# A change to a kernel

A Trainium2 kernel in raw Bass. Each change is traced through the code before it is run; then its result is given, and at the end why.

## The inputs

From the reference program:

~~~python
D_MODEL = 1024
BATCH = 1
SEQ = 512
DEPTH = 2
GRID_W = 64
CTX_LEN = 256
HEAD_DIM = 64
NA_HEADS = 4
NA_WIN_R = 8
NA_WIN_C = 16
ML_HEADS = 4
ML_CONV = 3
ML_CHUNK = 128
MLA_HEADS = 8
MLA_NOPE = 64
MLA_ROPE = 32
MLA_V = 64
Q_LORA = 384
KV_LORA = 256
NA_W = NA_HEADS * HEAD_DIM
ML_W = ML_HEADS * HEAD_DIM
MLA_W = MLA_HEADS * MLA_V
D_MIX = NA_W + ML_W + MLA_W
D_FF = -(-8 * D_MODEL // (3 * 256)) * 256
ROPE_BASE = 10000.0
EPS = 1e-6
Q_BLOCK = 128
NA_SCALE = HEAD_DIM ** -0.5
MLA_SCALE = (MLA_NOPE + MLA_ROPE) ** -0.5
IN_SPLITS = (NA_W, NA_W, NA_W, ML_W, ML_W, ML_W, ML_W, 4 * ML_HEADS, Q_LORA, KV_LORA, MLA_ROPE)
IN_OFFSETS = tuple(sum(IN_SPLITS[:i + 1]) for i in range(len(IN_SPLITS) - 1))
D_IN = sum(IN_SPLITS)
kernel_name = 'hybrid_na_mlstm_mla_dit_block'
_drawn_inputs = setup_inputs
def setup_inputs(seed: int = 0) -> dict:
    key = jax.random.key(seed)
    ks = jax.random.split(key, 24)
    D = D_MODEL
    def nrm(k, shape, s):
        return jax.random.normal(k, shape, jnp.float32) * s
    lin = jnp.linspace(3.0, 6.0, ML_HEADS, dtype=jnp.float32)
    zer = jnp.zeros((ML_HEADS,), jnp.float32)
    gate_base = jnp.concatenate([zer, lin, zer, lin])[None, :]
    return {
        'x': nrm(ks[0], (BATCH, SEQ, D), 1.0),
        'c': nrm(ks[1], (BATCH, D), 1.0),
        'ctx': nrm(ks[2], (BATCH, CTX_LEN, D), 1.0),
        'c_ctx': nrm(ks[3], (D,), 1.0),
        'w_mod': nrm(ks[4], (DEPTH, D, 6 * D), 0.5 * D ** -0.5),
        'b_mod': nrm(ks[5], (DEPTH, 6 * D), 0.02),
        'g_mix': 1.0 + nrm(ks[6], (DEPTH, D), 0.05),
        'g_ffn': 1.0 + nrm(ks[7], (DEPTH, D), 0.05),
        'w_in': nrm(ks[8], (DEPTH, D, D_IN), D ** -0.5),
        'b_gate': gate_base + nrm(ks[9], (DEPTH, 4 * ML_HEADS), 0.1),
        'na_qk_gain': 1.0 + nrm(ks[10], (DEPTH, 2, HEAD_DIM), 0.05),
        'na_rpb': nrm(ks[11], (DEPTH, NA_HEADS, 2 * NA_WIN_R - 1, 2 * NA_WIN_C - 1), 0.2),
        'ml_conv_w': nrm(ks[12], (DEPTH, ML_CONV, 2 * ML_W), ML_CONV ** -0.5),
        'ml_conv_b': nrm(ks[13], (DEPTH, 2 * ML_W), 0.02),
        'ml_head_gain': 1.0 + nrm(ks[14], (DEPTH, ML_HEADS, HEAD_DIM), 0.05),
        'mla_gq': 1.0 + nrm(ks[15], (DEPTH, Q_LORA), 0.05),
        'mla_gkv': 1.0 + nrm(ks[16], (DEPTH, KV_LORA), 0.05),
        'w_uq': nrm(ks[17], (DEPTH, Q_LORA, MLA_HEADS * (MLA_NOPE + MLA_ROPE)), Q_LORA ** -0.5),
        'w_ukv': nrm(ks[18], (DEPTH, KV_LORA, MLA_HEADS * (MLA_NOPE + MLA_V)), KV_LORA ** -0.5),
        'mla_qk_gain': 1.0 + nrm(ks[19], (DEPTH, 2, MLA_NOPE + MLA_ROPE), 0.05),
        'w_out': nrm(ks[20], (DEPTH, D_MIX, D), D_MIX ** -0.5),
        'w_ffn_in': nrm(ks[21], (DEPTH, D, 2 * D_FF), D ** -0.5),
        'w_ffn_out': nrm(ks[22], (DEPTH, D_FF, D), D_FF ** -0.5),
    }
def setup_inputs(seed=0):
    import zlib
    import numpy as np
    out = dict(_drawn_inputs(seed))
    spreads = {}
    factors = {'g_mix': 6.633,
     'na_qk_gain': 8.0,
     'na_rpb': 8.0,
     'ml_conv_b': 36.826,
     'ml_head_gain': 8.0,
     'mla_gq': 8.0,
     'mla_gkv': 8.0,
     'mla_qk_gain': 8.0}
    for name, (base, spread) in spreads.items():
        noise = np.random.default_rng([zlib.crc32(name.encode()), seed]).standard_normal(out[name].shape)
        drawn = base * np.exp(spread * noise) if base else spread * noise
        out[name] = __import__('jax').numpy.asarray(drawn.astype(out[name].dtype))
    for name, factor in factors.items():
        out[name] = (out[name] * factor).astype(out[name].dtype)
    return out
~~~

## The kernel

This version passes the check below. Parts that the changes do not touch are left out, as marked.

~~~python
import concourse.bass as bass
from concourse import mybir
from contextlib import ExitStack
import numpy as np
D_MODEL, SEQ, CTX_LEN, DEPTH = 1024, 512, 256, 2
TOK = CTX_LEN + SEQ
GRID_W, HEAD_DIM = 64, 64
NA_HEADS, NA_WIN_R, NA_WIN_C = 4, 8, 16
ML_HEADS, ML_CHUNK = 4, 128
MLA_HEADS, NOPE, ROPE, V_DIM = 8, 64, 32, 64
QK_DIM = NOPE + ROPE
Q_LORA, KV_LORA = 384, 256
# ... lines 13 to 15 left out
P = 128
KT = D_MODEL // P
TT = TOK // P
CT = CTX_LEN // P
# ... lines 20 to 23 left out
NA_X = 3
NA_QC, NA_G0, NA_VAR = (0, 16, 32, 48), (0, 1, 3, 4), (0, 1, 1, 2)
# ... lines 26 to 31 left out
NA_V, NA_QK, NA_OUT = 0, 2, 6
# ... lines 33 to 40 left out
for _n in FF_GROUPS:
    FF_IN.append(_u)
    FF_OUT.append(_u + 2 * _n)
# ... lines 44 to 56 left out
C_GMIX, C_GFFN, C_BMOD = 0, 8, 16
C_NAQ, C_NAK = 64, 66
# ... lines 59 to 63 left out
NCOL = 95
def psum_pair(ps, n):
    return ps[:, 1024 * n + 256:1024 * n + 1024]
def build(nc, x_t, c_t, w_mod, w_stream, cols, rpb, c_f32, c_rope, c_gate, c_dir, out):
# ... lines 68 to 70 left out
    with es:
        def sb(name, shape, dt=fp32, stack=es):
            return stack.enter_context(nc.sbuf_tensor(name, shape, dt))
        def sem(name):
            return es.enter_context(nc.semaphore(name))
# ... lines 76 to 79 left out
        psum = es.enter_context(nc.psum_tensor("psum", [P, 8 * 512], fp32))
        def bank(n):
            return psum[:, 512 * n:512 * n + 512]
        def head_bank(at):
            return bank(at)[:, 0:256] if at < 4 else bank(6 + at % 2)[:, 256 * (at % 2):256 * (at % 2) + 256]
        def bias_bank(l, g):
            return bank((6 if l else 4) + g % 2)
        def turned_values(n):
# ... lines 88 to 93 stand in the diff
            with ExitStack() as s:
                return fn(lambda name, shape, dt=fp32: sb(name, shape, dt, s))
        def norm_scope(a):
            d = dict(sq=a("n_sq", [P, 2, TOK]), t=a("n_t", [P, 2, TOK]))
            d["wm0"] = a("wm0", [P, HEAD_SLOTS, KT, 512])
            a("bias_front", [P, 2560])
            d["r"] = a("n_r", [P, TOK])
            return d
        def ring_scope(a):
# ... lines 103 to 109 stand in the diff
            with ExitStack() as s:
                d["vt"] = sb("navt", [P, 2, TOK], fp32, s)
            with ExitStack() as s:
                d.update(sq=sb("nasq", [P, TOK], fp32, s), r=sb("nar", [P, TOK], fp32, s), t=sb("nat", [P, TOK], fp32, s),
                         mask=sb("namask", [P, NA_X, 256], fp32, s))
            d.update(pthi=a("napthi", [P, 2, 4, 256], fp32r), s2=a("nas2", [P, 2, 512]),
                     bias=a("nabias", [P, 1 + NA_X * NA_HEADS, 256]))
# ... lines 117 to 124 left out
        def ml_scope(a):
            d = dict(qk1=a("mlqk1", [P, 2, TOK]), osig=a("mlosig", [P, 2, TOK]),
# ... lines 127 to 131 left out
            d.update(st=a("mlst", [P, 2, TT - 1, 2, 65]), zero=a("mlzero", [P, 65]),
# ... lines 133 to 143 left out
        def ma_scope(a):
            d = dict(cqhi=a("cqhi", [P, 3, TOK], fp32r), cqlo=a("cqlo", [P, 3, TOK], fp32r),
                     ckhi=a("ckhi", [P, 2, TOK], fp32r), cklo=a("cklo", [P, 2, TOK], fp32r),
                     sqk=a("masqk", [P, TOK]), sqq=a("masqq", [P, TOK]), kr=a("krraw", [P, TOK]),
                     qhi=a("maqhi", [P, 2, TOK], fp32r), qlo=a("maqlo", [P, 2, TOK], fp32r),
                     khi=a("makhi", [P, 2, TOK], fp32r), klo=a("maklo", [P, 2, TOK], fp32r),
# ... lines 150 to 153 left out
        def ff_scope(a):
            return dict(uhi=a("uhi", [P, 8, TOK], fp32r), ulo=a("ulo", [P, 8, TOK], fp32r), macc=a("ffmacc", [P, 2, 2, 256]),
                        sa=a("ffsa", [P, 2, TOK]), uf=a("ffuf", [P, 2, TOK]))
        RNG, NRM, NA, ML, MA, FF = (scope(f) for f in (ring_scope, norm_scope, na_scope, ml_scope, ma_scope, ff_scope))
# ... lines 158 to 168 left out
        lc = sb("lc", [P, DEPTH, NCOL])
# ... lines 170 to 193 left out
        act_chain, dve_chain = sem("act_chain"), sem("dve_chain")
# ... lines 195 to 197 left out
        r_done, t_done, h_hi, h_lo = sem("r_done"), sem("t_done"), sem("h_hi"), sem("h_lo")
        s_ps, s_nmx, s_exp, s_rs, s_sc = (sem(x) for x in ("scores", "negmax", "exps", "inv_rowsum", "probs_scaled"))
# ... lines 200 to 206 left out
        sq2, rs2 = sem("head_squares"), sem("head_rsqrt")
        nak_x, nav_x, nav_t, nav_lo = (sem(x) for x in ("na_keys_x", "na_values_out", "na_values_turned", "na_values_lo"))
        bias_ps, bias_ev, o_ps = sem("bias_ps"), sem("bias_ev"), sem("o_ps")
# ... lines 210 to 241 left out
        def att_plan():
            plan, s, b = {}, 0, 0
            for l in range(DEPTH):
                for pr in range(NA_HEADS // 2):
                    steps = []
# ... lines 247 to 253 left out
        PLAN = att_plan()
        def queries(x, kind, t):
            at = P * t if kind == "c" else CTX_LEN + P * t
            return x[:, at:at + P]
        def query_order(x, e):
            return x[:, CTX_LEN:].rearrange("p (t m c e) -> p e m t c", t=4, m=4, c=16, e=2)[:, e]
        def grid_order(x, e):
            return x[:, CTX_LEN:].rearrange("p (m e t c) -> p e m t c", m=4, e=2, t=4)[:, e]
# ... lines 262 to 269 left out
        def NAQK(l, pr, part):
            return 3 * (2 * l + pr) + ("q", "kx", "kc").index(part) + 1
# ... lines 272 to 306 left out
        def latent_input(j, full):
            src = ML["raw"][:, j, :] if j < 4 else ML["raw2"][:, 0, :]
            n, hi_, lo_ = (j, MA["ckhi"], MA["cklo"]) if j < 2 else (j - 2, MA["cqhi"], MA["cqlo"])
# ... lines 310 to 327 left out
        def lead_fills(full):
            two = range(2 if full else 1)
# ... lines 330 to 386 left out
        def _(sp):
# ... lines 388 to 392 left out
            sp.dma_start(lc[:, :, :], cols).then_inc(cols_in, 16)
# ... lines 394 to 409 left out
            for n in range(0, MOD_HEAD, 2):
# ... lines 411 to 413 left out
                for half in range(2):
                    sp.dma_start(NRM["wm0"][:, HEAD_SLOT[c], 4 * half:4 * half + 4, :],
                                 w_mod[0, c, :, 4 * half:4 * half + 4, :]).then_inc(mod0_in[c], 16)
# ... lines 417 to 461 left out
        def _(act):
            A = nc.scalar.activation
            chain, hi_next, nph, smalls = [0], [0], [0], [0]
            def seq(ins):
                chain[0] += 1
                ins.then_inc(act_chain, 1)
                act.wait_ge(act_chain, chain[0])
# ... lines 469 to 499 left out
            def square_of(l, which, full, k):
                n0, q0 = 16 * l + 8 * which, 0 if full else CTX_LEN
                if k >= 2:
                    act.wait_ge(sq_used, n0 + k - 1)
                A(norm_bufs(l, which)[0][:, k % 2, q0:], xres[:, k, q0:], ACT.Square).then_inc(sq_done, 1)
            def norm_phase(l, which, full):
                exp_ln_table()
                n0 = 16 * l + 8 * which
                q0 = 0 if full else CTX_LEN
# ... lines 509 to 519 left out
                rsqrt_of(NRM["r"][:, q0:], psum_pair(psum, 3)[:, q0:], 1.0 / D_MODEL).then_inc(r_done, 1)
# ... lines 521 to 529 left out
                for k in range(KT):
# ... lines 531 to 533 left out
                    rr = ranges(full)
                    for r0, r1 in rr:
                        ins = A(hhi[:, k, r0:r1], tb[:, k % 2, r0:r1], ACT.Identity,
                                bias=mods[:, l, 24 * which + k, cls(r0):cls(r0) + 1])
# ... lines 538 to 540 left out
            def na_inputs(l, full):
                u, q0 = u0(l, NA_QK), 0 if full else CTX_LEN
# ... lines 543 to 564 left out
                A(NA["sq"][:, q0:], psum_pair(psum, 2)[:, q0:], ACT.Square).then_inc(sq2, 1)
# ... lines 566 to 568 left out
                act.wait_ge(ev_ps, NAQK(l, 0, "q"))
                rsqrt_of(NA["r"][:, q0:], psum_pair(psum, 0 if l else 1)[:, q0:], 1.0 / HEAD_DIM).then_inc(rs2, 1)
# ... lines 571 to 574 left out
                A(NA["ks"][:, 0, CTX_LEN:], psum_pair(psum, 3)[:, CTX_LEN:], ACT.Square).then_inc(sq2, 1)
                act.wait_ge(w_used, u + 2)
                A(NA["ks"][:, 0, 0:CTX_LEN], psum_pair(psum, 3)[:, 0:CTX_LEN], ACT.Square).then_inc(sq2, 1)
                for part, cs in NAK_PARTS:
                    act.wait_ge(ev_ps, NAQK(l, 0, part))
                    rsqrt_of(NA["ks"][:, 1, cs], psum_pair(psum, 1)[:, cs], 1.0 / HEAD_DIM).then_inc(rs2, 1)
                his(u + 4)
            def na_pair(l, pr, full):
                u, q0 = u0(l, NA_QK) + 2 * pr, 0 if full else CTX_LEN
                act.wait_ge(w_used, u + 1)
                his(u + 3)
                A(NA["sq"][:, q0:], psum_pair(psum, 2)[:, q0:], ACT.Square).then_inc(sq2, 1)
                act.wait_ge(nak_x, 2 * l + pr + 1)
                A(NA["ks"][:, 0, CTX_LEN:], psum_pair(psum, 3)[:, CTX_LEN:], ACT.Square).then_inc(sq2, 1)
                act.wait_ge(ev_ps, NAQK(l, pr, "q"))
                rsqrt_of(NA["r"][:, q0:], psum_pair(psum, 0)[:, q0:], 1.0 / HEAD_DIM).then_inc(rs2, 1)
                act.wait_ge(w_used, u + 2)
                A(NA["ks"][:, 0, 0:CTX_LEN], psum_pair(psum, 3)[:, 0:CTX_LEN], ACT.Square).then_inc(sq2, 1)
                for part, cs in NAK_PARTS:
                    act.wait_ge(ev_ps, NAQK(l, pr, part))
                    rsqrt_of(NA["ks"][:, 1, cs], psum_pair(psum, 1)[:, cs], 1.0 / HEAD_DIM).then_inc(rs2, 1)
                his(u + 4)
            def att_act(l, pr):
                steps = PLAN[l, pr]
                def exp_of(s, b, kind, t, a):
# ... lines 600 to 603 left out
                    st = stat[:, s % 2, :]
                    A(NA["p"][:, s % 3, 0:nk], NA["s2"][:, s % 2, 0:nk], ACT.Exp, bias=st[:, 0:1], scale=-1.0,
                      accum_out=st[:, 4:5]).then_inc(s_exp, 1)
# ... lines 607 to 624 left out
            def ml_act(l, full):
                rows, tm, e, va, kt = ML["rows"], ML["tm"], ML["e"], ML["va"], ML["kt"]
                q0 = 0 if full else CTX_LEN
# ... lines 628 to 632 left out
                A(rows[:, 2, :], rows[:, 2, :], ACT.Ln, bias=1.0).then_inc(ml_a, 1)
# ... lines 634 to 648 left out
                for i in range(2):
                    u = u0(l, ML_O) + i
                    act.wait_ge(w_used, u + 1)
                    A(ML["osig"][:, i, q0:], psum_pair(psum, i)[:, q0:], ACT.Sigmoid).then_inc(ml_a, 1)
# ... lines 653 to 682 left out
                def weights(i):
                    h, cs = ml_unit(l, i)
                    for d in range(2):
# ... lines 686 to 688 left out
                        for n, c in enumerate(cs):
                            ins = A(e[:, i % 2, d, P * n:P * n + P], bank(2 + d)[:, P * n:P * n + P], ACT.Exp,
                                    bias=tm[:, c, 0, 32 * d + h:32 * d + h + 1])
# ... lines 692 to 702 left out
                def keep(j):
# ... lines 704 to 706 left out
                    A(src[:, p0:], psum_pair(psum, 3 if j < 4 else 1)[:, p0:], ACT.Copy).then_inc(ml_a, 1)
                    his(u + 3)
                weights(0)
                for i in range(MLU):
# ... lines 711 to 731 left out
                    if i == 7:
                        act.wait_ge(ml_a, A_(l, "raw_q0"))
                        A(MA["kr"][:, q0:], ML["raw"][:, 2, q0:], ACT.Square).then_inc(ml_a, 1)
# ... lines 735 to 741 left out
                A(MA["sqk"][:, q0:], ML["raw"][:, 3, q0:], ACT.Square).then_inc(ml_a, 1)
                A(MA["sqq"][:, q0:], ML["raw2"][:, 0, q0:], ACT.Square).then_inc(ml_a, 1)
                rsqrt_of(MA["r"][:, 1, :], psum_pair(psum, 3), 1.0 / KV_LORA).then_inc(ml_a, 1)
                act.wait_ge(ml_t, T_(l, "nq2"))
                rsqrt_of(MA["r"][:, 0, q0:], psum_pair(psum, 1)[:, q0:], 1.0 / Q_LORA).then_inc(ml_a, 1)
                for j, name in enumerate(MAJ):
                    act.wait_ge(ml_d, D_(l, f"t_{name}"))
                    src, hi_, _, p0 = latent_input(j, full)
                    A(hi_[:, p0:], src[:, p0:], ACT.Copy).then_inc(ml_a, 1)
                u = u0(l, MA_KR)
                act.wait_ge(w_used, u + 1)
                A(ML["raw2"][64:128, 1, :], psum_pair(psum, 3)[64:128, :], ACT.Copy).then_inc(ml_a, 1)
# ... lines 754 to 756 left out
            def latent_act(l, full):
# ... lines 758 to 787 left out
                def k_rsqrt(h):
                    if G(h):
                        act.wait_ge(k_lo, G(h))
                    for x, (c0, c1) in enumerate(((CTX_LEN, TOK), (0, CTX_LEN))):
                        src, b = filled("sumk", h, x)
                        A(rk[:, c0:c1], src[:, 0:c1 - c0], ACT.Ln, bias=eps[:, 0:1], scale=1.0 / QK_DIM).then_inc(bank_free[b], 1)
# ... lines 794 to 804 left out
                def k_round(h):
                    act.wait_ge(k_t, G(h) + 1)
                    A(MA["khi"][0:96, h % 2, :], rk[0:96, :], ACT.Copy).then_inc(k_hi, 1)
                def q_round(h):
                    act.wait_ge(q_t, G(h) + 1)
                    A(MA["qhi"][0:96, h % 2, 0:qw], rq[0:96, 0:qw], ACT.Copy).then_inc(q_hi, 1)
                def row(h, x):
                    src, b = filled("row", h, x)
                    cs = (XQ, CQ)[x]
                    A(MA["qhi"][96:97, h % 2, cs], src[96:97, 0:cs.stop - cs.start], ACT.Copy, scale=-1.0).then_inc(bank_free[b], 1)
# ... lines 815 to 895 left out
            def ff_act(l, full):
                q0 = 0 if full else CTX_LEN
                j0 = 0
                for g, n in enumerate(FF_GROUPS):
                    b = u0(l, FF_IN[g])
                    his(b + 4)
                    for j in range(j0, j0 + n):
# ... lines 903 to 908 left out
                        else:
                            A(FF["sa"][:, par, q0:], ff_psum(par, 0, full), ACT.Silu).then_inc(ff_sa, 1)
# ... lines 911 to 944 left out
        def _(pe):
            mm = nc.tensor.matmul
# ... lines 947 to 952 left out
            def mm3(dst, ah, al, bh, bl, first, last):
                mm(dst, ah, bh, start=first, stop=False)
                mm(dst, ah, bl, start=False, stop=False)
                return mm(dst, al, bh, start=False, stop=last)
# ... lines 957 to 1060 left out
            def norm_phase(l, which, full):
# ... lines 1062 to 1072 left out
                for r0, r1 in ranges(full):
                    ins = mm(psum_pair(psum, 3)[:, r0:r1], ones, norm_bufs(l, which)[1][:, 0, r0:r1], start=True, stop=True)
# ... lines 1075 to 1077 left out
            def na_sums(l, pr, part, pair, src, rr):
                pe.wait_ge(sq2, NAQK(l, pr, part))
                for r0, r1 in rr:
                    ins = mm(psum_pair(psum, pair)[:, r0:r1], ones2, src[:, r0:r1], start=True, stop=True)
                ins.then_inc(ev_ps, 1)
            def na_inputs(l, full):
                ua, ub = u0(l, NA_V), u0(l, NA_V) + 1
                for k in range(KT):
# ... lines 1086 to 1094 left out
                    for f in range(2):
                        a = slice(c + P * f, c + P * f + P)
                        mm3(bank(f), wh[:, a], wl[:, a], hhi[:, k, CTX_LEN:], hlo[:, k, CTX_LEN:], k == 0, k == KT - 1)
                        ins = mm3(bank(2 + f)[:, 0:CTX_LEN], wh[:, a], wl[:, a], hhi[:, k, 0:CTX_LEN], hlo[:, k, 0:CTX_LEN],
# ... lines 1099 to 1112 left out
                for g in range(16):
# ... lines 1114 to 1131 left out
                    for r0, r1 in ranges(full or j):
                        ins = mm3(psum_pair(psum, 2 + j)[:, r0:r1], wh[:, P * k:P * k + P], wl[:, P * k:P * k + P],
# ... lines 1134 to 1151 left out
                na_sums(l, pr, "q", 0, NA["sq"], ranges(full))
                feature_unit(u + 1, 3, [(0, CTX_LEN)])
                na_sums(l, pr, "kx", 1, NA["ks"][:, 0, :], [(CTX_LEN, TOK)])
                na_sums(l, pr, "kc", 1, NA["ks"][:, 0, :], [(0, CTX_LEN)])
                keep_warm(40)
# ... lines 1157 to 1172 stand in the diff
                        pe.wait_ge(pt_lo, s - 1)
                    for k in range(2 if kind == "c" else 4):
                        ins = nc.tensor.transpose(bank(3 + s % 2)[:, P * k:P * k + P], NA["p"][:, s % 3, P * k:P * k + P], ident)
                    ins.then_inc(t_ps, 1)
                def values(part, s, b, kind, t, a):
                    tiles = (0, 1) if kind == "c" else (0, 1) + NA_VX[t]
                    half = len(tiles) // 2
# ... lines 1180 to 1182 left out
                            pe.wait_ge(o_lo, 2 * (b - 1))
                    for k in (range(half), range(half, 2 * half))[part]:
                        vh, vl = (NA[x][:, tiles[k], P * pr:P * pr + P] for x in ("vhi", "vlo"))
                        ins = mm3(bank(6 + b % 2)[:, 0:256], vh, vl, NA["pthi"][:, b % 2, k, :],
                                  NA["ptlo"][:, b % 2, k, :], k == 0, k == len(tiles) - 1)
# ... lines 1188 to 1199 stand in the diff
            def ml_pe(l, full):
                rows, e, va, selr, qk = ML["rows"], ML["e"], ML["va"], ML["selr"], (ML["qk0"], ML["qk1"])
                nmod = [MOD_GATE]
                def mods_one():
                    if l == 0:
# ... lines 1205 to 1210 left out
                for i, pair in enumerate((0, 1, 3, 0, 1)):
# ... lines 1212 to 1218 left out
                def v_tiles(b):
                    for t in (2 * b, 2 * b + 1):
                        dst = bank((6, 7, 4)[b])[:, 256 * (t % 2):256 * (t % 2) + 256]
                        for k in range(KT):
                            wh, wl = (ah, al) if k < 4 else (bh, bl)
                            c = 256 * (k % 4)
                            mm(dst, hhi[:, k, P * t:P * t + P], wh[:, c:c + 256], start=k == 0, stop=False)
                            mm(dst, hlo[:, k, P * t:P * t + P], wh[:, c:c + 256], start=False, stop=False)
                            ins = mm(dst, hhi[:, k, P * t:P * t + P], wl[:, c:c + 256], start=False, stop=k == KT - 1)
# ... lines 1228 to 1233 left out
                def turn_out(pr, part, dst):
                    for n, c in enumerate(range(CT, TT) if part == "x" else range(CT)):
                        ins = nc.tensor.transpose(dst[:, P * n:P * n + P], ML["kt"][:, c, P * pr:P * pr + P], ident)
                    ins.then_inc(ml_t, 1)
                def exponents(i):
# ... lines 1239 to 1241 left out
                    for d in range(2):
# ... lines 1243 to 1245 left out
                        mm(dst, selr[:, x:x + P], ML["chi"][:, r0:r0 + w], start=True, stop=False)
                        mm(dst, selr[:, x:x + P], ML["clo"][:, r0:r0 + w], start=False, stop=False)
                        mm(dst, identb[:, :], dirmask[:, d, :].unsqueeze(1).broadcast_to([P, len(cs), P]),
                           start=False, stop=True).then_inc(ml_t, 1)
                def products(i):
# ... lines 1251 to 1254 left out
                    for n, c in enumerate(cs):
                        s = slice(P * c, P * c + P)
                        ins = mm(bank(0)[:, P * n:P * n + P], x[lo:lo + 64, 1, s], x[lo:lo + 64, 0, s], start=True, stop=True)
                    ins.then_inc(ml_t, 1)
                def intra(i):
# ... lines 1260 to 1262 left out
                    for d in range(2):
                        for n, c in enumerate(cs):
                            o = 65 * (len(cs) * d + n)
                            ins = mm(bank(4)[:, o:o + 65], e[:, i % 2, d, P * n:P * n + P], va[:, c, h, :], start=True, stop=True)
                    ins.then_inc(ml_t, 1)
                def inter(i):
# ... lines 1269 to 1273 left out
                    for d in range(2):
                        for n, c in enumerate(cs):
                            o, at = 65 * (len(cs) * d + n), CHUNKS[d].index(c)
                            st = ML["st"][lo:lo + 64, pr, at - 1, d, :] if at else ML["zero"][lo:lo + 64, :]
                            ins = mm(bank(1)[:, o:o + 65], qk[pr][lo:lo + 64, 0, P * c:P * c + P], st, start=True, stop=True)
                    ins.then_inc(ml_t, 1)
                def updates(pr, banks):
                    pe.wait_ge(ml_d, D_(l, f"kw{pr}"))
                    for d in range(2):
                        for n in range(TT - 1):
                            c = CHUNKS[d][n]
                            for a in range(2):
                                ins = mm(banks[d][64 * a:64 * a + 64, 65 * n:65 * n + 65], ML["kw"][:, d, c, 64 * a:64 * a + 64],
# ... lines 1287 to 1386 left out
            def latent_pe(l, full):
# ... lines 1388 to 1415 left out
                def scores(h, i):
                    dst, b = fill("st", h, i)
                    sl = h % 2
                    kh, kl, qh, ql = (MA[x][0:97, sl, :] for x in ("khi", "klo", "qhi", "qlo"))
# ... lines 1420 to 1488 left out
                def k_sums(h):
                    pe.wait_ge(k_sq, G(h) + 1)
                    for x, (r0, r1) in enumerate(ranges(True)):
                        dst, b = fill("sumk", h, x)
                        mm(dst[:, 0:r1 - r0], ones[0:96, :], MA["sqk"][0:96, r0:r1], start=True, stop=True).then_inc(bank_full[b], 1)
# ... lines 1494 to 1586 left out
            def ff_in_unit(u, par, ab, full, quarters=False):
                wh, wl = (whi[:, u % 2, :], wlo[:, u % 2, :]) if quarters else unit(u)
                dst = ff_psum(par, ab, full)
                if full:
                    rr = ((0, 512), (512, TOK)) if ab == 0 else ((0, 256), (256, TOK))
                else:
                    rr = ((CTX_LEN, TOK),)
                q0 = rr[0][0]
# ... lines 1595 to 1602 left out
            def ff_first(l, full):
                u = u0(l, FF0)
                if full:
                    parts = ((0, 0, 512, bank(0)), (0, 512, TOK, bank(6)[:, 0:256]),
                             (1, 0, 256, bank(1)[:, 256:512]), (1, 256, TOK, bank(2)))
                else:
                    parts = ((0, CTX_LEN, TOK, bank(0)), (1, CTX_LEN, TOK, bank(1)))
# ... lines 1610 to 1667 left out
        def _(dve):
            V = nc.vector
            chain, nph, taken = [0], [0], [0]
            def seq(ins):
                chain[0] += 1
                ins.then_inc(dve_chain, 1)
                dve.wait_ge(dve_chain, chain[0])
# ... lines 1675 to 1679 left out
            def split(hi, lo, src):
                seq(V.tensor_copy(hi, src))
                return V.tensor_tensor(lo, src, hi, ALU.subtract)
            def mod_take(l, n0, n1, src):
# ... lines 1684 to 1688 left out
                bias = lc[:, l, C_BMOD + 2 * n0:C_BMOD + 2 * n1].unsqueeze(2).broadcast_to([P, m, 2])
                V.tensor_tensor(mods[:, l, 2 * n0:2 * n1, :],
                                src[:, 4 * n0:4 * n1].rearrange("p (m c) -> p m c", c=2), bias, ALU.add)\
# ... lines 1692 to 1694 left out
            def mod_mix(l, w, k0=0, k1=KT):
                for c in range(2):
                    ins = V.scalar_tensor_tensor(amix[:, l, w, k0:k1, c], mods[:, l, 24 * w + 8 + k0:24 * w + 8 + k1, c], 1.0,
                                                 lc[:, l, C_GMIX + 8 * w + k0:C_GMIX + 8 * w + k1], ALU.add, ALU.mult)
                seq(ins)
            def head_take(k0, k1):
                dve.wait_ge(mod_tr, k1)
                pick = lambda x: x.rearrange("p (w k c) -> p w k c", w=2, c=2)[:, :, k0:k1, :]
                bias = lc[:, 0, C_BMOD:C_BMOD + 2 * KT].rearrange("p (w k) -> p w k", w=2)[:, :, k0:k1]
                V.tensor_tensor(mods[:, 0, 0:2 * KT, :].rearrange("p (w k) c -> p w k c", w=2)[:, :, k0:k1, :],
                                pick(bank(7)[:, 0:4 * KT]), bias.unsqueeze(3).broadcast_to([P, 2, k1 - k0, 2]), ALU.add)\
# ... lines 1706 to 1709 left out
            def add_square(l, which, full, k):
                n0, q0 = 16 * l + 8 * which, 0 if full else CTX_LEN
                sq, tb = norm_bufs(l, which)
                acc = tb[:, 0, q0:]
                dve.wait_ge(sq_done, n0 + k + 1)
                if k:
                    dve.wait_ge(sq_used, n0 + k)
                    V.tensor_tensor(acc, acc, sq[:, k % 2, q0:], ALU.add).then_inc(sq_used, 1)
                else:
                    V.tensor_copy(acc, sq[:, 0, q0:]).then_inc(sq_used, 1)
            def norm_phase(l, which, full):
                n0 = 16 * l + 8 * which
                rr = ranges(full)
# ... lines 1723 to 1735 left out
                def lower(k):
                    dve.wait_ge(h_hi, n0 + k + 1)
                    for r0, r1 in rr:
# ... lines 1739 to 1742 left out
                for k in range(KT):
# ... lines 1744 to 1750 left out
                    for r0, r1 in rr:
# ... lines 1752 to 1758 left out
            def out_tile(l, part, ubase, nk, full, m):
# ... lines 1760 to 1764 left out
                for r0, r1 in ranges(full):
                    ins = V.scalar_tensor_tensor(xres[:, m, r0:r1], psum_pair(psum, m % 4)[:, r0:r1],
                                                 mods[:, l, 16 + m, cls(r0):cls(r0) + 1],
                                                 xres[:, m, r0:r1], ALU.mult, ALU.add)
                ins.then_inc(x_free, 1)
            def out_add(l, part, ubase, nk, full):
                for m in range(KT):
# ... lines 1772 to 1786 stand in the diff
                for h, w, x in parts:
                    ins = V.tensor_tensor(w, x, h, ALU.subtract)
                seq(ins)
            def na_key(l, pr):
                for part, cs in NAK_PARTS:
                    dve.wait_ge(rs2, NAQK(l, pr, part))
                    ins = V.scalar_tensor_tensor(NA["t"][:, cs], psum_pair(psum, 3)[:, cs], lc[:, l, C_NAK:C_NAK + 1],
                                                 NA["ks"][:, 1, cs], ALU.mult, ALU.mult)
                seq(ins)
                ctx, grid = NA["t"][:, 0:CTX_LEN], NA["t"][:, CTX_LEN:].rearrange("p (r g c) -> p r g c", g=8, c=8)
                V.tensor_copy(NA["khi"][:, 0:CTX_LEN], ctx)
                seq(V.tensor_copy(key_order(NA["khi"]), grid))
                V.tensor_tensor(NA["klo"][:, 0:CTX_LEN], ctx, NA["khi"][:, 0:CTX_LEN], ALU.subtract)
                seq(V.tensor_tensor(key_order(NA["klo"]), grid, key_order(NA["khi"]), ALU.subtract))
# ... lines 1801 to 1804 left out
            def bias_windows(l):
                V.memset(NA["bias"][:, 0, :], 0.0)
                dve.wait_ge(mask_in, 16 * (l + 1))
                dve.wait_ge(bias_ev, BIAS(l, 2 * BIAS_QUADS))
                for v in range(NA_X):
                    at = 64 * (2 - v)
                    V.tensor_tensor(NA["bias"][:, 1 + v::NA_X, :],
# ... lines 1812 to 1818 left out
            def na_inputs(l, full):
                for g in range(16):
                    if l and g in (0, 2, 5):
                        for x in range(2):
                            bias_out(l, (0, 2, 5).index(g), x)
                    for n in {3: (0, 1), 4: (2,), 6: (3, 4)}.get(g, ()):
# ... lines 1825 to 1844 stand in the diff
                def max_of(s, b, kind, t, a):
                    dve.wait_ge(s_ps, s + 1)
                    if s >= 2:
# ... lines 1848 to 1859 stand in the diff
                    if s >= 2:
                        dve.wait_ge(s_sc, s - 1)
                    V.reciprocal(stat[:, s % 2, 6:7], stat[:, s % 2, 4:5]).then_inc(s_rs, 1)
                def lo_of(s, b, kind, t, a):
                    nk = 2 if kind == "c" else 4
                    dve.wait_ge(pt_hi, s + 1)
# ... lines 1866 to 1868 left out
                def o_of(s, b, kind, t, a):
                    dve.wait_ge(pv_ps, b + 1)
                    rows = slice(64 * a, 64 * a + 64)
                    src = bank(6 + b % 2)[rows, P * a:P * a + P]
                    if kind == "x":
                        src = src.rearrange("p (m c e) -> p m c e", m=4, e=2)
                    hi_, lo_ = (outputs(NA[x][rows, pr, :], kind, t) for x in ("ohi", "olo"))
                    seq(V.tensor_copy(hi_, src))
                    V.tensor_tensor(lo_, src, hi_, ALU.subtract).then_inc(o_lo, 1)
                N = len(steps)
                max_of(*steps[0])
                for n in range(N + 5):
                    if n + 1 < N:
                        max_of(*steps[n + 1])
                    if n < N:
                        rs_of(*steps[n])
                    if n >= 5:
                        o_of(*steps[n - 5])
                    if 1 <= n < N + 1:
                        lo_of(*steps[n - 1])
                dve.wait_ge(o_lo, steps[-1][0] + 1)
            def ml_dve(l, full):
                rows, tm, e, va, qk, hin = ML["rows"], ML["tm"], ML["e"], ML["va"], (ML["qk0"], ML["qk1"]), ML["hin"]
                small, st, kt, den = ML["small"], ML["st"], ML["kt"], ML["den"]
                c0, q0 = (0, 0) if full else (CT, CTX_LEN)
# ... lines 1894 to 1905 left out
                V.tensor_scalar(rows[:, 0, :], psum_pair(psum, 0)[0:36, :], lc[0:36, l, C_GM:C_GM + 1],
                                lc[0:36, l, C_GI:C_GI + 1], ALU.mult, ALU.add)
                V.tensor_scalar(rows[:, 1, :], psum_pair(psum, 0)[64:100, :], lc[0:36, l, C_GM:C_GM + 1],
                                lc[0:36, l, C_GF:C_GF + 1], ALU.mult, ALU.add).then_inc(ml_d, 1)
                def conv(pr, a, u, pair):
                    dve.wait_ge(w_used, u + 1)
                    src, y, i = psum_pair(psum, pair), qk[pr][:, a, :], 2 * a + pr
                    w = [lc[:, l, C_CONV + 4 * i + j:C_CONV + 4 * i + j + 1] for j in range(4)]
                    seq(V.tensor_scalar(y, src, w[1], w[3], ALU.mult, ALU.add))
# ... lines 1915 to 1917 left out
                    seq(V.drain())
# ... lines 1919 to 1924 left out
                seq(V.scalar_tensor_tensor(rows[:, 1, :], rows[:, 1, :], 0.0, rows[:, 2, :], ALU.min, ALU.subtract))
                def scan(d, out_row, in0, in1, op0, op1, r0, r1, init):
                    rs = slice(32 * d, 32 * d + 4)
# ... lines 1928 to 1935 left out
                seq(scan(1, 4, lf, gi, ALU.add, ALU.max, 0, CTX_LEN, 0.0))
                seq(scan(1, 4, lf, gi, ALU.add, ALU.max, CTX_LEN, TOK, m[32:36, 0:1]))
                seq(V.tensor_tensor(rows[:, 2, :], b, m, ALU.subtract))
                seq(V.tensor_tensor(rows[:, 0, :], gi, b, ALU.subtract))
# ... lines 1940 to 1945 left out
                seq(V.tensor_copy(small[32:36, 1, :], c_[32:36, 0:TOK:L]))
# ... lines 1947 to 2059 left out
                def lower(j):
                    dve.wait_ge(ml_a, A_(l, f"hi_{MAJ[j]}"))
                    src, hi_, lo_, p0 = latent_input(j, full)
# ... lines 2063 to 2072 left out
            def latent_dve(l, full):
# ... lines 2074 to 2108 left out
                def k_rest(h):
                    dve.wait_ge(k_hi, G(h) + 1)
                    V.tensor_tensor(MA["klo"][0:96, h % 2, :], rk[0:96, :], MA["khi"][0:96, h % 2, :], ALU.subtract).then_inc(k_lo, 1)
                def q_rest(h):
                    dve.wait_ge(q_hi, G(h) + 1)
                    V.tensor_tensor(MA["qlo"][0:96, h % 2, 0:qw], rq[0:96, 0:qw], MA["qhi"][0:96, h % 2, 0:qw],
                                    ALU.subtract).then_inc(q_lo, 1)
# ... lines 2116 to 2224 left out
            def mod_product(n):
# ... lines 2226 to 2228 left out
                for half in range(2):
                    h = 2 * (e - MOD_HEAD) + half
                    dve.wait_ge(ring_in[h % RING], 16 * (h // RING + 1))
                    for j in range(4):
                        if half or j:
                            dve.wait_ge(mod_sums, 8 * n + 4 * half + j)
# ... lines 2235 to 2243 left out
            def ff_dve(l, full):
                q0 = 0 if full else CTX_LEN
                j0 = 0
                for g, n in enumerate(FF_GROUPS):
                    b, bo = u0(l, FF_IN[g]), u0(l, FF_OUT[g])
                    gj, gx = l * HG + j0, l * XPL + (2 + g) * KT
                    for j in range(j0, j0 + n):
                        uf, hi_, lo_ = FF["uf"][:, j % 2, q0:], FF["uhi"][:, j - j0, q0:], FF["ulo"][:, j - j0, q0:]
                        dve.wait_ge(ff_sa, l * HG + j + 1)
                        V.tensor_tensor(uf, FF["sa"][:, j % 2, q0:], ff_psum(j % 2, 1, full), ALU.mult).then_inc(ff_uf, 1)
                        dve.wait_ge(ff_uf, l * HG + j + 1)
                        V.tensor_copy(hi_, uf).then_inc(ff_uhi, 1)
                        dve.wait_ge(ff_uhi, l * HG + j + 1)
                        V.tensor_tensor(lo_, uf, hi_, ALU.subtract).then_inc(ff_free, 1)
# ... lines 2258 to 2284 left out
            def constants():
# ... lines 2286 to 2288 left out
                seq(V.tensor_scalar(lc[:, :, C_NAQ:C_NAQ + 2], lc[:, :, C_NAQ:C_NAQ + 2],
                                    HEAD_DIM ** -0.5, None, ALU.mult))
            for l in range(DEPTH):
                full = l < DEPTH - 1
                norm_phase(l, 0, True)
                seq(V.drain())
# ... lines 2295 to 2310 left out
                seq(V.drain())
                ff_dve(l, full)
                barrier()
def weight_units(w_in, w_uq, w_ukv, w_out, w_ffn_in, w_ffn_out):
# ... lines 2315 to 2322 left out
    for l in range(DEPTH):
        def put(u, *parts):
            flat = np.concatenate([x.reshape(P, -1) for x in parts], axis=1)
# ... lines 2326 to 2328 left out
        for half in range(2):
            put(NA_V + half, wi[:, 4 * half:4 * half + 4, o_v:o_v + na])
            put(ML_V + half, wi[:, 4 * half:4 * half + 4, o_ml + 2 * ml:o_ml + 3 * ml])
# ... lines 2332 to 2338 left out
        for at, n in ((0, 0), (64, 1), (32, 2), (96, 3)):
# ... lines 2340 to 2365 left out
        for g_, n in enumerate(FF_GROUPS):
# ... lines 2367 to 2371 left out
            j0 += n
    return s.reshape(DEPTH * UNITS, P, UW)
def columns(g_mix, g_ffn, b_mod, na_qk_gain, b_gate, ml_conv_w, ml_conv_b, ml_head_gain, mla_gq, mla_gkv, mla_qk_gain):
    c = np.zeros((P, DEPTH, NCOL), np.float32)
    tiles = lambda v: v.reshape(-1, P).T
    for l in range(DEPTH):
# ... lines 2378 to 2385 stand in the diff
            c[32 * d:32 * d + ML_HEADS, l, C_GI] = g[2 * d]
            c[32 * d:32 * d + ML_HEADS, l, C_GF] = g[2 * d + 1]
            c[32 * d:32 * d + ML_HEADS, l, C_GM] = 1.0
        for i in range(4):
            for j in range(3):
# ... lines 2391 to 2400 left out
def tables():
# ... lines 2402 to 2412 left out
    for v, qc in enumerate((NA_QC[0], NA_QC[1], NA_QC[3])):
# ... lines 2414 to 2436 left out
def arrays_of(x, c, ctx, c_ctx, w_mod, b_mod, g_mix, g_ffn, w_in, b_gate, na_qk_gain, na_rpb, ml_conv_w, ml_conv_b,
# ... lines 2438 to 2444 left out
    return {
# ... lines 2446 to 2449 left out
        "cols": columns(*(n(a) for a in (g_mix, g_ffn, b_mod, na_qk_gain, b_gate, ml_conv_w, ml_conv_b, ml_head_gain,
# ... lines 2451 to 2454 left out
def kernel(**inputs):
# ... lines 2456 to 2459 left out
    aps = [nc.dram_tensor(k, v.shape, mybir.dt.from_np(v.dtype), kind="ExternalInput").ap() for k, v in arrays.items()]
    aps.append(nc.dram_tensor("out", (P, KT, SEQ), mybir.dt.float32, kind="ExternalOutput").ap())
# ... lines 2462 to 2465 left out
~~~

## The check

Each version is built for the chip and then run in the instruction-level simulator with its race detector on. The run must end, and the outputs must be finite and agree with the reference within bounds. A version can fail by a data race, a semaphore race, a deadlock, NaN or inf, wrong values, a read of memory that it has not written, or a refusal by the build. The simulator fills memory that was never written with NaN and refuses most reads of bytes that still belong to an earlier tile. The race detector takes semaphore waits and drains, with what follows from them, as order. Queue order serves between TensorE's matmuls and transposes, except in the row-tile case below; on another engine it does not order a compute instruction's write after an earlier compute instruction's read, whatever the distance. It also counts as data races, when nothing orders them, two engines on one PSUM bank and 32-partition quadrant, reads included; two matmuls from different row tiles of one tiling mode into one bank and quadrant; and two Pool instructions in which different Q7 cores both read or both write the same 16 partitions, the cores being counted from each operand's start partition. A wait on an engine's compute instruction covers its earlier compute instructions. Most reads of SBUF or PSUM bytes last written under another tensor's name are refused, padding included.

## Change 1, to the kernel above

~~~diff
--- before.py
+++ after.py
@@ -88,6 +88,8 @@
             return bank(1 + n % 3)
         def turned_bank(n):
             return bank(7 - n % 2)
+        def score_bank(s):
+            return bank((0, 1, 2, 5)[s % 4])
         def gate_bank(part):
             return bank(0)[:, 0:256] if part == "chunk" else bank(0)[:, 256:512]
         def scope(fn):
@@ -103,7 +105,8 @@
             a("below_ring", [P, RING_AT])
             return dict(wm=a("wm", [P, RING, 4, 256]), row=a("modrow", [P, 512]))
         def na_scope(a):
-            d = dict(qhi=a("naqhi", [P, 2, TOK], fp32r), qlo=a("naqlo", [P, 2, TOK], fp32r),
+            a("na_spare", [P, 2, TOK])
+            d = dict(qhi=a("naqhi", [P, TOK], fp32r), qlo=a("naqlo", [P, TOK], fp32r),
                      khi=a("nakhi", [P, TOK], fp32r), klo=a("naklo", [P, TOK], fp32r),
                      vhi=a("navhi", [P, NA_TILES, 256], fp32r), vlo=a("navlo", [P, NA_TILES, 256], fp32r),
                      ohi=a("naohi", [P, 2, TOK], fp32r), olo=a("naolo", [P, 2, TOK], fp32r))
@@ -1157,16 +1160,18 @@
             def att_pe(l, pr):
                 steps = PLAN[l, pr]
                 def scores(s, b, kind, t, a):
-                    if s >= 3:
+                    if s >= 4:
                         pe.wait_ge(s_nmx, s - 2)
-                    dst = bank(s % 3)
-                    qh, ql = (queries(NA[x][:, a, :], kind, t) for x in ("qhi", "qlo"))
-                    ins = mm3(dst[:, 0:CTX_LEN], qh, ql, NA["khi"][:, 0:CTX_LEN], NA["klo"][:, 0:CTX_LEN], True, True)
+                    rr = [(0, CTX_LEN, 0)]
                     if kind == "x":
-                        at = CTX_LEN + 64 * NA_G0[t]
-                        kh, kl = (NA[x][:, at:at + 256] for x in ("khi", "klo"))
-                        ins = mm3(dst[:, CTX_LEN:512], qh, ql, kh, kl, True, True)
-                    ins.then_inc(s_ps, 1)
+                        rr.append((CTX_LEN, 512, 64 * NA_G0[t]))
+                    for r0, r1, at in rr:
+                        for n, (q, k) in enumerate((("qhi", "khi"), ("qhi", "klo"), ("qlo", "khi"))):
+                            for x in range(2):
+                                half = slice(64 * x, 64 * x + 64)
+                                ins = mm(score_bank(s + x)[:, r0:r1], queries(NA[q][half, :], kind, t),
+                                         NA[k][half, r0 + at:r1 + at], start=n == 0, stop=n == 2)
+                    ins.then_inc(s_ps, 2)
                 def turn(s, b, kind, t, a):
                     pe.wait_ge(s_sc, s + 1)
                     if s >= 2:
@@ -1188,12 +1193,12 @@
                     if part:
                         ins.then_inc(pv_ps, 1)
                 N = len(steps)
-                for st in steps[0:3]:
+                for st in steps[0:4:2]:
                     scores(*st)
                 for n in range(N + 2):
                     if n < N:
                         turn(*steps[n])
-                    if n + 3 < N:
+                    if n % 2 and n + 3 < N:
                         scores(*steps[n + 3])
                     if n >= 2:
                         values(n % 2, *steps[n - 1 - n % 2])
@@ -1772,15 +1777,13 @@
                     out_tile(l, part, ubase, nk, full, m)
                     if part == 1 and m:
                         add_square(l, 1, full, m - 1)
-            def query_scale(l, full, a):
-                q0, g = 0 if full else CTX_LEN, C_NAQ + a
-                seq(V.scalar_tensor_tensor(NA["t"][:, q0:], psum_pair(psum, 2)[:, q0:], lc[:, l, g:g + 1],
+            def na_query(l, full):
+                q0, t = 0 if full else CTX_LEN, NA["t"]
+                seq(V.scalar_tensor_tensor(t[:, q0:], psum_pair(psum, 2)[:, q0:], lc[:, l, C_NAQ:C_NAQ + 1],
                                            NA["r"][:, q0:], ALU.mult, ALU.mult))
-            def query_split(l, full, a):
-                hi_, lo_, t = NA["qhi"][:, a, :], NA["qlo"][:, a, :], NA["t"]
-                parts = [(query_order(hi_, e), query_order(lo_, e), grid_order(t, e)) for e in range(2)]
+                parts = [(query_order(NA["qhi"], e), query_order(NA["qlo"], e), grid_order(t, e)) for e in range(2)]
                 if full:
-                    parts.append((hi_[:, 0:CTX_LEN], lo_[:, 0:CTX_LEN], t[:, 0:CTX_LEN]))
+                    parts.append((NA["qhi"][:, 0:CTX_LEN], NA["qlo"][:, 0:CTX_LEN], t[:, 0:CTX_LEN]))
                 for h, _, x in parts:
                     ins = V.tensor_copy(h, x)
                 seq(ins)
@@ -1825,20 +1828,14 @@
                         values_lo(l, n)
                     if g == 7:
                         bias_windows(l)
-                    if g == 14:
-                        dve.wait_ge(rs2, NAQK(l, 0, "q"))
-                        query_scale(l, full, 0)
-                query_split(l, full, 0)
-                query_scale(l, full, 1)
-                query_split(l, full, 1)
+                dve.wait_ge(rs2, NAQK(l, 0, "q"))
+                na_query(l, full)
                 if l == 0:
                     mod_take(0, MOD_HEAD, MOD_GATE, gate_bank("turn"))
                 na_key(l, 0)
             def na_pair(l, pr, full):
                 dve.wait_ge(rs2, NAQK(l, pr, "q"))
-                for a in range(2):
-                    query_scale(l, full, a)
-                    query_split(l, full, a)
+                na_query(l, full)
                 na_key(l, pr)
             def att_dve(l, pr):
                 steps = PLAN[l, pr]
@@ -1848,12 +1845,12 @@
                         dve.wait_ge(s_exp, s - 1)
                     lowest = stat[:, s % 2, 0:1]
                     if kind == "c":
-                        V.tensor_tensor_reduce(NA["s2"][:, s % 2, 0:256], bank(s % 3)[:, 0:256], NA["bias"][:, 0, :],
+                        V.tensor_tensor_reduce(NA["s2"][:, s % 2, 0:256], score_bank(s)[:, 0:256], NA["bias"][:, 0, :],
                                                -1.0, -NEG, ALU.add, ALU.min, lowest).then_inc(s_nmx, 1)
                     else:
                         w = 1 + NA_X * (2 * pr + a) + NA_VAR[t]
                         two = lambda x: x.rearrange("p (k n) -> p k n", k=2)
-                        V.tensor_tensor_reduce(two(NA["s2"][:, s % 2, :]), two(bank(s % 3)), NA["bias"][:, 0:w + 1:w, :],
+                        V.tensor_tensor_reduce(two(NA["s2"][:, s % 2, :]), two(score_bank(s)), NA["bias"][:, 0:w + 1:w, :],
                                                -1.0, -NEG, ALU.add, ALU.min, lowest).then_inc(s_nmx, 1)
                 def rs_of(s, b, kind, t, a):
                     dve.wait_ge(s_exp, s + 1)
@@ -2378,8 +2375,7 @@
         c[:, l, C_GMIX:C_GMIX + KT] = tiles(g_mix[l])
         c[:, l, C_GFFN:C_GFFN + KT] = tiles(g_ffn[l])
         c[:, l, C_BMOD:C_BMOD + 48] = tiles(b_mod[l])
-        c[0:64, l, C_NAQ] = na_qk_gain[l, 0]
-        c[64:128, l, C_NAQ + 1] = na_qk_gain[l, 0]
+        c[0:64, l, C_NAQ] = c[64:128, l, C_NAQ] = na_qk_gain[l, 0]
         c[0:64, l, C_NAK] = c[64:128, l, C_NAK] = na_qk_gain[l, 1]
         g = b_gate[l].reshape(4, ML_HEADS)
         for d in range(2):
~~~

### Trace

1. Hunks in order.
 - `score_bank(s)` is new: banks 0, 1, 2, 5 by `s % 4`.
 - `na_scope`: `na_spare` [P, 2, TOK] is added; `naqhi`/`naqlo` shrink from [P, 2, TOK] to [P, TOK].
 - `scores`: one call now covers both heads of a pair with 64-partition operands, into `score_bank(s)` and `score_bank(s + 1)`; the threshold becomes `s >= 4`; `s_ps` rises by 2.
 - PE loop: prologue `steps[0:4:2]`; later scores only at odd n.
 - `query_scale`/`query_split` become `na_query`; the g == 14 early call goes.
 - `max_of` reads `score_bank(s)`.
 - `columns`: one full gain column at `C_NAQ`.

2. Space and addresses. Before, qhi and qlo took 2·TOK each, 4·TOK in all. After, spare 2 + qhi 1 + qlo 1 = 4·TOK. `nakhi` and everything later keep their addresses. The new qhi and qlo both lie where old qlo was. If the norm scope shares that base, this is the place of `n_t`; the ML scope's `mlosig` [P, 2, TOK] likewise follows `mlqk1` there. `n_t` is last used for `hhi`/`hlo`, which the q features consume before `rs2` can release `na_query`. `osig` is written by ACT after `act.wait_ge(w_used, u + 1)`, a PE signal later than the attention matmuls, and such a wait covers PE's earlier reads of qhi. No bytes gain a new unordered neighbour. `na_spare` is never read.

3. Step order. Do a pair's two steps sit together, a = 0 first? Lines 247 to 253 are left out. `values(n % 2, *steps[n - 1 - n % 2])` takes only odd steps (n = 2, 3 use `steps[1]`; n = 4, 5 use `steps[3]`), and `o_lo` is waited as `2 * (b - 1)`. So each b has two consecutive steps of one tile. That a equals `s % 2` is the natural nesting and is not contradicted. Steps number 12 per pair in layer 0 (six tiles, two heads) and 8 in layer 1, so pairs start at s = 0, 12, 24, 32, all 0 mod 4.

4. Row tiles. Partitions 0–63 and 64–127 are two row tiles of one mode, which the Trainium skill (PSUM) forbids in one bank at the same time. In `score_bank(s + x)` with s even, x = 0 goes to banks 0 or 2 and x = 1 to banks 1 or 5. Since every pair starts at 0 mod 4, no bank sees both tiles within attention. Starts at 0 and 64 are legal, and `products` already uses `x[lo:lo + 64]`. That later use of bank 0 from either tile comes after PE has waited on DVE and ACT work that follows the last scores (step 7).

5. Accumulation. For each bank, n = 0 starts, n = 1 adds, n = 2 stops; interleaving x alternates banks only. For kind "x" the second range starts after the first is complete. Its start clears the bank's bits but not its data, and nothing more is added to columns 0–255. Column ranges: for t = 1, `at` = 64, keys 320–576 go to columns 256–512, as the old `CTX_LEN + 64 * NA_G0[t]` did. Operands: `queries(NA[q][half, :], ...)` slices 128 columns; M = 128, K = 64, N = 256, fp32r, both operands starting on the same partition. The result equals the old sum, whose other half was multiplied by a zero gain.

6. Semaphore values.
 - Prologue: scores(0) brings `s_ps` to 2, scores(2) to 4. `max_of` waits for s + 1: 1, 2, 3, 4, all met.
 - n = 1: turn(1), then scores(4) waits `s_nmx >= 2`; banks 0 and 1 were read by maxima 0 and 1.
 - n = 3: scores(6) waits for 4; banks 2 and 5 were read by maxima 2 and 3.
 - N = 12, n = 7: scores(10) waits for 8; n = 9 would be step 12, not below N.
 - Next pair, s = 12: waits for 10, covering 8 and 9; s = 14 waits for 12.
 
 `s_ps` ends at 12, matching the next pair's first wait for 13. One engine increments it, in matmul order; the skill gives matmuls completing in program order, so the increment on the x = 1 matmul also covers x = 0. The skill gives compute increments as 1. Is an increment of 2 refused? The skill's DMA increments already use a larger amount through the same `then_inc(sem, n)` form, and nothing printed limits this count for an engine instruction; this remains a small doubt.

7. Deadlock. DVE at n does `max_of(n + 1)`, `rs_of(n)`, `o_of(n - 5)`, `lo_of(n - 1)`. At n = 3, `max_of(4)` needs scores(4), issued after turn(1), which needs `rs_of(1)` from DVE n = 1. PE scores(6) at n = 3 needs `max_of(3)`, DVE n = 2, which needs exp 2. turn(3) needs `rs_of(3)`, which follows `max_of(4)`, already fed. At n = 5, `max_of(6)` needs scores(6) from PE n = 3, and `o_of(0)` needs values part 1 at PE n = 3. Last: `max_of(11)` at n = 10 needs scores(10), PE n = 7. No cycle.

8. Bank 5 is the new bank. Earlier users: `bias_bank` for l = 0 (4 and 5), and `psum_pair(psum, 2)`, half of bank 4 and all of 5. The bias is drained before `bias_windows` passes `bias_ev`, and ACT's square of pair 2 raises `sq2`, which PE awaits in `na_sums`. DVE's read is in `na_query`, followed by a completing `seq`, then `na_key`; the scores need the khi/klo made there. The PE wait for these is in left-out lines, but any wait that makes the keys safe comes after `na_query` on DVE. Turns use 3 and 4, values 6 and 7, so nothing else uses 5 within attention. On leaving, is DVE's read of s = 11 ordered before the next q features in pair 2? turn(11) waits `s_sc >= 12`, which follows `s_exp` and hence `s_nmx` for step 11. Closed.

9. `na_query`. One scale into t with `seq`, copies with `seq`, then the subtractions with `seq(ins)`. `na_key` overwrites t only after that. Where `full` is false, qhi columns 0–255 are not written and steps of kind "c" should not exist in that layer. `query_order(NA["qhi"], e)` takes a 2-D tensor, as `key_order(NA["khi"])` does. The g == 14 removal takes its `rs2` wait with it, but the same wait stands after the loop. The rest of the loop is `bias_out`, `values_lo`, `bias_windows`; no increment is lost except the private `dve_chain`, counted in Python. For pair 1, `rs2` follows PE sums issued after the previous attention's reads of qhi.

10. Gain. `c[0:64]` and `c[64:128]` both get `na_qk_gain[l, 0]` at column 64. `constants` scales columns 64 and 65; column 65 is zero from `np.zeros`. `C_NAK` = 66 is untouched. Each partition reads its own head's value.

11. Weighing. No fault found. The riskiest new access is the PE write of bank 5 in scores(2); the PE wait that makes the keys safe, which comes after `na_query` on DVE, closes its entry, and turn's `pe.wait_ge(s_sc, s + 1)` closes its exit. Remaining doubt lies in the unseen step plan and the increment of 2. A pass is expected.

Verdict before the run: it passes the check (chance of passing: 86 in 100).

### Result

The version passed the check. It also gave the right result on a Trainium2 chip.

## Why change 1 passed

A near version failed with a data race:

~~~text
RaceCondition: Single-core race (core 0)
WRITE(nag) without proper synchronization with prior op WRITE(n_r) which is Activation instruction #12, but this WRITE is only synchronized with Activation instructions through #10.
Prior Instruction I-754 : ACT Activation wait:S[act_chain]>=2 out=[dt.float32@n_r_set:[[768, 128], [1, 768]]] in=[dt.float32@n_r_set:[[768, 128], [1, 768]], 0, -0.5, 0] func=ActivationFunctionType.Exp  update:S[r_done]++1
Current Instruction I-15962 : DVE TensorCopy wait:S[bias_ps]>=3 out=[dt.float32@nag_set+256:[[1536, 128], [384, 4], [1, 64]]] in=[dt.float32@psum_set+2048:[[4096, 128], [1, 32], [32, 8]]]  update:S[bias_ev]++1
~~~

From that version to this one:

~~~diff
--- before.py
+++ after.py
@@ -106,4 +106,5 @@
             return dict(wm=a("wm", [P, RING, 4, 256]), row=a("modrow", [P, 512]))
         def na_scope(a):
+            a("na_spare", [P, 2, TOK])
             d = dict(qhi=a("naqhi", [P, TOK], fp32r), qlo=a("naqlo", [P, TOK], fp32r),
                      khi=a("nakhi", [P, TOK], fp32r), klo=a("naklo", [P, TOK], fp32r),
~~~

The change could most easily have broken in addresses, not arithmetic. `naqhi` and `naqlo` shrink from 4·TOK to 2·TOK floats per partition. Without compensation, every later allocation in `na_scope` moves down by 2·TOK = 1536 floats, 6144 bytes. `a("na_spare", [P, 2, TOK])` puts those floats back, so the later buffers keep their addresses.

The near version differs only by that line. Its message names I-15962, a DVE TensorCopy into `nag` that waits on `bias_ps`, and I-754, the Activation `Exp` into `n_r` that raises `r_done`. The DVE write is ordered only through Activation #10, while I-754 is #12. The two tensors share bytes once `nag` sits 1536 floats lower. No wait was removed there: in the passing kernels the address protects this early bias copy. The line that allocates `nag` is left out, so its exact distance from `n_r` is not pinned. The deciding rule, from the check and the message, is that two engines' writes to the same bytes need a semaphore order.

The second risk, different row tiles in one bank, is closed by `score_bank(s + x)`: x = 0 uses banks 0 and 2, x = 1 banks 1 and 5, and pair starts 0, 12, 24, 32 are multiples of 4.

The trace in hindsight. The forecast was right. Step 2 decided it: 2 + 1 + 1 = 4·TOK, so later addresses stay. It did not name `nag` against `n_r`, the overlap that the near run exposes, and step 11 ranked bank 5 as riskiest instead.

Step 7 is false in "which needs exp 2", as the trace numbers steps from 0: `max_of(3)` waits for `s_exp` >= 2, met by the exps of steps 0 and 1. The absence of a cycle still holds.

Steps 3, 8 and 9 rest partly on left-out lines: the step plan, the PE wait for the keys, and the order of pair 1's sums. Step 2's shared scope base is also conditional. The simulator and chip results settle that an increment of 2 on `s_ps` works in this kernel.

To carry over. When a buffer in a scope that reuses another scope's memory shrinks, compute how far each later allocation moves. Check whether it lands on bytes with an earlier access, by another engine or the same one, that no wait or drain orders, or hold the addresses with a spare.
